# A change to a kernel

A Trainium2 kernel in raw Bass. Each change is traced through the code before it is run; then its result is given, and at the end why.

## The inputs

From the reference program:

~~~python
D_MODEL = 1024
BATCH = 1
SEQ = 256
DEPTH = 1
HEAD_DIM = 64
N_Q_HEADS = 8
N_KV_HEADS = 2
Q_PER_KV = N_Q_HEADS // N_KV_HEADS
ATTN_WIDTH = N_Q_HEADS * HEAD_DIM
KV_WIDTH = N_KV_HEADS * HEAD_DIM
WINDOW = 128
ATTN_BLOCK = WINDOW
ROPE_THETA = 10000.0
CONV_WIDTH = D_MODEL - ATTN_WIDTH
CONV_K = 3
IN_PROJ_WIDTH = ATTN_WIDTH + 2 * KV_WIDTH + 3 * CONV_WIDTH
SPLITS = (ATTN_WIDTH, ATTN_WIDTH + KV_WIDTH, ATTN_WIDTH + 2 * KV_WIDTH,
          ATTN_WIDTH + 2 * KV_WIDTH + CONV_WIDTH, ATTN_WIDTH + 2 * KV_WIDTH + 2 * CONV_WIDTH)
PEER_HEADS = 8
PEER_KEYS = 128
PEER_EXPERTS = PEER_KEYS * PEER_KEYS
PEER_TOPK = 16
PEER_QDIM = 256
PEER_HALF = PEER_QDIM // 2
PEER_CHUNK = 128
N_MOD = 6
EPS = 1e-6
NEG = -1e30
N_META = 16
S5_WIDTH = D_MODEL // 2
S5_GROUP = 16
S5_GROUPS = S5_WIDTH // S5_GROUP
S5_STATE = 64
DT_MIN = 1e-3
DT_MAX = 1e-1
M_HEADS = 4
M_DK = D_MODEL // 8
M_DV = D_MODEL // 4
M_QK_WIDTH = M_HEADS * M_DK
M_V_WIDTH = M_HEADS * M_DV
M_CHUNK = 64
def setup_inputs(seed=0):
    out = dict(first_inputs(seed))
    for name, value in second_inputs(seed + 1).items():
        if name != "x":
            out[name + "_2"] = value
    return out
def setup_inputs(seed=0):
    import zlib
    import numpy as np
    out = dict(_drawn_inputs(seed))
    spreads = {}
    factors = {'norm1_g': 6.857,
     'q_norm_g': 8.0,
     'k_norm_g': 8.0,
     'sinks': 64.0,
     'attn_out_g': 8.0,
     'conv_out_g': 8.0,
     'norm2_g': 8.0,
     'peer_wq': 3.906,
     'peer_subkeys': 3.933,
     'peer_u': 4.337,
     'peer_v': 3.873,
     'qk_conv_b_2': 8.0,
     's5_lambda_re_2': 64.0,
     's5_lambda_im_2': 58.248,
     's5_log_dt_2': 60.952,
     's5_b_re_2': 64.0,
     's5_b_im_2': 64.0,
     's5_c_re_2': 64.0,
     's5_c_im_2': 64.0,
     'm_norm_g_2': 7.803,
     'ln1_b_2': 2.681,
     'b_up_2': 4.607,
     'ln2_b_2': 2.759}
    for name, (base, spread) in spreads.items():
        noise = np.random.default_rng([zlib.crc32(name.encode()), seed]).standard_normal(out[name].shape)
        drawn = base * np.exp(spread * noise) if base else spread * noise
        out[name] = __import__('jax').numpy.asarray(drawn.astype(out[name].dtype))
    for name, factor in factors.items():
        out[name] = (out[name] * factor).astype(out[name].dtype)
    return out
~~~

## The kernel

This version passes the check below. Parts that the changes do not touch are left out, as marked.

~~~python
from contextlib import ExitStack
import math
import numpy as np
import concourse.bass as bass
from concourse import mybir
ALU = mybir.AluOpType
ACT = mybir.ActivationFunctionType
F32 = mybir.dt.float32
U32 = mybir.dt.uint32
I32 = mybir.dt.int32
X = mybir.AxisListType.X
P = 128
D = 1024
KD = D // P
SEQ = 256
TT = SEQ // P
META = 16
LEN = META + SEQ
HD = 64
NQ, NKV = 8, 2
QPK = NQ // NKV
AW = NQ * HD
QKW = (NQ + NKV) * HD
CW = D - AW
CT = CW // P
# ... lines 26 to 29 left out
HEADS, KEYS, TOPK = 8, 128, 16
# ... lines 31 to 33 left out
MH, DK, DV = 4, 128, 256
# ... lines 35 to 42 left out
RING = 3
CHUNK = 4096
GW = 12
# ... lines 46 to 52 left out
SUM_BANK = 2
WQB_AT = {2 * _i: _i for _i in range(8)}
WQ_AT = {17: 8, 20: 9, 23: 10, 26: 11, 36: 12, 39: 13, 42: 14, 45: 15}
SCORE_AT = {15: [(0, 1), (1, 1)], 28: [(2, 0), (2, 1)], 47: [(3, 0), (3, 1)]}
ADA_AT = {52: 10, 56: 11}
PACK = [("c", KD), ("conv_w", 3 * CT), ("conv_g", CT), ("b_uqk", 12), ("qk_w", 32), ("qk_b", 8),
        ("lam_re", SI), ("lam_im", SI), ("s5_d", 4), ("b_up", FF // P)]
PACK_AT, PACK_W = {}, 0
for _name, _w in PACK:
    PACK_AT[_name] = (PACK_W, PACK_W + _w)
# ... lines 63 to 84 stand in the diff
    ada(10, 12)
    by_tile = [(nm + str(t), m) for t in range(TT) for nm in ("u", "q2", "k2") for m in range(4)]
    for nm, c in (("u", U0), ("q2", Q0), ("k2", K0)):
        add("in2", "w_in_2", c, 512, gs=by_tile if nm == "k2" else [])
    for n in range(2):
        add("in2", "w_in_2", V0 + 512 * n, 512, gs=[("v2", 3 * n + t) for t in range(3)])
    for nm, c in (("o2", O0), ("gs", GS0), ("gm", GM0)):
        for n in range(2):
            add("in2", "w_in_2", c + 512 * n, 512, gs=[(nm, TT * n + t) for t in range(TT)])
    for n in range(2):
        add("glu", "s5_w_glu_2", D * n, D, kt=4, gs=[("glu", 4 * n + i) for i in range(4)])
    for n in range(2):
        add("mo", "m_w_out_2", 512 * n, 512, gs=[("mo", TT * n + t) for t in range(TT)])
    for n in range(2):
        add("wo", "w_o_2", 512 * n, 512, gs=[("wo", TT * n + t) for t in range(TT)])
    for n in range(8):
# ... lines 101 to 109 stand in the diff
NARROW = {("wq", _i): (0, 1) for _i in range(8, HP)}
NARROW.update({("wqb", _i): (0, 1) for _i in range(8)})
# ... lines 112 to 114 left out
GROUP_BANK, GROUP_USE = {}, {}
# ... lines 116 to 125 left out
def build(nc, T, out):
    with ExitStack() as ctx:
        def sb(name, shape, dt=F32):
            return ctx.enter_context(nc.sbuf_tensor(name, shape, dt))
        def sem(name):
            return ctx.enter_context(nc.semaphore(name))
# ... lines 132 to 136 left out
        ring = sb("weight_ring", [P, RING, CHUNK])
        xres = sb("xres", [P, TT, D])
        featT = sb("featT", [P, KD, LEN])
        hbuf = sb("hbuf", [P, TT, D])
        modr = sb("modr", [P, 6 * D])
        wk = sb("work", [P, 8704])
        G = sb("gathered", [P, GW * D])
        vec = sb("vectors", [P, 4 * D])
        pack = sb("pack", [P, PACK_W])
        ident = sb("ident", [P, P])
# ... lines 147 to 155 left out
        uT = sb("uT", [P, 4, LEN])
# ... lines 157 to 170 left out
        col2 = sb("mlstm_cols", [P, 52])
        psum = ctx.enter_context(nc.psum_tensor("psum", [P, 8, 512], F32))
# ... lines 173 to 188 stand in the diff
        junk_n2 = wk[:, 3072:4096]
        ada_part = vec[:, 2816:3840].rearrange("p (s n) -> p s n", s=2)
        rp = wk[:, 2304:3584].rearrange("p (n a b) -> p n a b", n=2, b=HD // 2)
        A1, A2, attn_g = vec[:, 0:D], vec[:, D:2 * D], vec[:, 2 * D:2 * D + AW]
        qg, kg = vec[:, 2560:2624], vec[:, 2624:2688]
        sinks = vec[:, 2688:2696]
        shift1, scale1, gate1, shift2, scale2, gate2 = (modr[:, D * i:D * (i + 1)] for i in range(6))
# ... lines 196 to 209 left out
        sc = wk[:, 0:4096].rearrange("p (t b a k) -> p t b a k", t=TT, b=4, a=4)
# ... lines 211 to 239 left out
        gs = G[:, 5132:7180].rearrange("p (t n) -> p t n", t=TT)
# ... lines 241 to 246 left out
        PT = wk[:, 0:3072].rearrange("p (b h n) -> p b h n", b=3, h=MH)
        hm = wk[:, 3072:5120].rearrange("p (t n) -> p t n", t=TT)
        tmp2 = wk[:, 5120:7168].rearrange("p (t n) -> p t n", t=TT)
        ffT = wk[:, 0:8192].rearrange("p (k n) -> p k n", k=FF // P)
# ... lines 251 to 257 stand in the diff
        turn_read = sem("turn_read")
        u_full = [sem(f"u_full{i}") for i in range(NU)]
        v_full = [sem(f"v_full{i}") for i in range(NV)]
        S_ = {}
        def flag(name):
            if name not in S_:
                S_[name] = sem(name)
            return S_[name]
        def group_wait(eng, name, i):
            g = (name, i)
            eng.wait_ge(bank_full[GROUP_BANK[g]], GROUP_USE[g] + 1)
        def bank_of(name, i):
            return psum[:, GROUP_BANK[(name, i)], :]
        def read_out(ins, name, i):
            ins.then_inc(bank_free[GROUP_BANK[(name, i)]], 1)
        block = ctx.enter_context(nc.Block())
        ss, sd, rs = (st[:, 2 * i:2 * i + 2] for i in range(3))
        qss, qrs = st[:, 12:32], st[:, 32:52]
        rmax, esink, den4 = st[:, 52:56], st[:, 56:60], st[:, 60:64]
        c_act = st[:, 64:72]
        eps_c, ln_eps_c = st[:, 72:73], st[:, 73:74]
# ... lines 279 to 283 left out
        css = wk[:, 3584:3840]
        lr, th, thk, thc, mag, cosv, sinv, lbr, lbi, fr, fi, n2, ta, tb, ts_ = (
# ... lines 286 to 297 stand in the diff
        turns += [("ada", i, 0) for i in (10, 11)]
        turns += [("meta", 0, q) for q in range(2)]
# ... lines 300 to 303 left out
        for nm in ("hm", "mix", "hb"):
            turns += [(nm, t, q) for t in range(TT) for q in range(2)]
        turn_no = {u: n for n, u in enumerate(turns)}
        def turn_bank(*u):
            return psum[:, 4 + turn_no[u] % 2, :]
        def turn_wait(eng, *u):
            eng.wait_ge(turned, turn_no[u] + 1)
        def turn_read_wait(eng, *u):
            eng.wait_ge(turn_read, turn_no[u] + 1)
        def read_wait(eng, name, i):
            g = (name, i)
            eng.wait_ge(bank_free[GROUP_BANK[g]], GROUP_USE[g] + 1)
# ... lines 316 to 321 left out
        def rowvec(name, lo, hi):
            return T[name][lo:hi].partition_broadcast(P)
# ... lines 324 to 341 stand in the diff
                        sp.dma_start(dst, rowvec(name, 0, D)).then_inc(flag("in_ln0"), 16)
                    sp.dma_start(xmeta, T["meta_tokens_2"]).then_inc(flag("in_ln0"), 16)
                    sp.dma_start(bc_raw, T["s5_bc"]).then_inc(flag("in_bc"), 16)
# ... lines 345 to 351 stand in the diff
                            flag("in_bias2"), 16)
            for t in range(TT):
                sp.wait_ge(flag("fin_ready"), t + 1)
                sp.dma_start(out[t * P:(t + 1) * P, :], fin[:, t, :]).then_inc(flag("stored"), 16)
            sp.wait_ge(flag("stored"), 16 * TT)
        @block.gpsimd
        def _(pool):
# ... lines 359 to 401 left out
            def gather_v(e):
# ... lines 403 to 408 stand in the diff
                ).then_inc(v_full[slot], 16)
# ... lines 410 to 414 left out
            for t in range(3):
                for n in range(2):
                    read_wait(pool, "v2", 3 * n + t)
# ... lines 418 to 422 left out
            for i, (nm, dst) in enumerate((("o2", otok), ("gs", gs), ("gm", gm))):
                for j in range(2 * TT):
                    read_wait(pool, nm, j)
# ... lines 426 to 435 left out
        def _(pe):
            used = [0]
            def begin_turn(*u):
                if turn_no[u] >= 2:
                    pe.wait_ge(turn_read, turn_no[u] - 1)
                return turn_bank(*u)
            def transpose_tile(name, t, src, rows_=P, ready=None):
                for q in range(2):
                    bank = begin_turn(name, t, q)
                    if ready and q == 0:
                        pe.wait_ge(*ready)
                    for j in range(4):
                        k = 4 * q + j
                        last = pe.transpose(bank[:, j * rows_:(j + 1) * rows_],
                                            src[:, k * P:(k + 1) * P], ident[0:rows_, 0:rows_])
                    last.then_inc(turned, 1)
# ... lines 452 to 460 stand in the diff
                    pe.wait_ge(bank_free[bank], use)
                for k in range(kt):
# ... lines 463 to 466 left out
                last.then_inc(bank_full[bank], 1)
            def by_token(name, i, t, w, src, n=512, col=0, kt=KD, base=0, m=P, mid=None):
                group(name, i, lambda k: src[:, k, base + t * P:base + t * P + m],
                      lambda k: w[:, k, col:col + n], kt, m, n, mid)
# ... lines 471 to 478 stand in the diff
                        k = 2 * j + c
                        last = pe.matmul(bank[32 * j:32 * j + 32, :],
                                         c_act[:, k:k + 1].broadcast_to([P, 32]),
                                         w[:, k, :], start=(c == 0), stop=(c == 1))
                last.then_inc(turned, 1)
            def ada_sum(i):
                turn_read_wait(pe, "ada", i, 0)
                group("ada", i, lambda k: quarter_rows[:, :], lambda k: ada_part[:, i % 2, :], 1, P, 512)
# ... lines 487 to 493 left out
            def tile_by_tile(name, src, ready, products, turn=None, before=None):
# ... lines 495 to 501 left out
                for t in range(TT):
# ... lines 503 to 506 left out
                    turn_read_wait(pe, name, t, units - 1)
# ... lines 508 to 515 left out
            def first_chunk(name, ready, nm):
                w = next_chunk()
                transpose_tile(name, 0, hbuf[:, 0, :], ready=(flag(ready), 1))
                turn_read_wait(pe, name, 0, 1)
                for t in range(TT):
                    lo, hi = t * P, (t + 1) * P
                    for m in range(4):
                        bank, use = GROUP_BANK[(nm, m)], GROUP_USE[(nm, m)]
                        if t == 0:
                            pe.wait_ge(bank_free[bank], use)
# ... lines 526 to 530 left out
                        if t:
                            last.then_inc(bank_full[bank], 1)
# ... lines 533 to 564 stand in the diff
                    bank = begin_turn("P", t, 2 * s + b)
                    for j in range(QPK):
# ... lines 567 to 572 stand in the diff
                        last = pe.matmul(psum[:, 6, j * HD:(j + 1) * HD], pT[:, b, j, :],
# ... lines 574 to 611 stand in the diff
                for j in range(4):
                    last = pe.transpose(bank[:, j * P:(j + 1) * P], attn[:, t, j * P:(j + 1) * P],
                                        ident[:, :])
                last.then_inc(turned, 1)
            def score_step(b, t):
                bank = begin_turn("sc", t, b)
                for j in range(4):
                    last = pe.matmul(bank[:, j * KEYS:(j + 1) * KEYS],
                                     qpT[:, t, 4 * b + j, :], skT[:, 4 * b + j, :],
# ... lines 621 to 635 stand in the diff
            for a in range(4):
                by_feature("wqa", a, wq_w[0], a, 0, P)
            pe.wait_ge(flag("in_sk"), 16)
# ... lines 639 to 644 stand in the diff
                by_feature("wqa", a, wq_w[1], a % 4, 0, P)
            for a in range(4, 8):
                read_wait(pe, "wqa", a)
            score_step(1, 0)
            transpose_tile("h2", 1, hbuf[:, 1, :], ready=(flag("h2_ready"), 2))
            turn_read_wait(pe, "h2", 1, 1)
# ... lines 651 to 660 left out
            def tile_columns(nm, t):
                if t == 0:
                    in2_chunks[nm] = next_chunk()
# ... lines 664 to 670 stand in the diff
                    a = WQB_AT[e]
                    by_feature("wqb", a, wq_w[a // 4], a % 4, P, SEQ)
# ... lines 673 to 677 left out
                for b, t in SCORE_AT.get(e, ()):
                    for a in range(4 * b, 4 * b + 4):
                        read_wait(pe, "wqb" if b < 2 else "wq", a)
# ... lines 681 to 686 left out
            for e in range(EXPERTS):
                sum_expert(EXPERTS + e)
                if e == 40:
                    transpose_tile("meta", 0, xmeta, rows_=META, ready=(flag("meta_ready"), 1))
                    transpose_tile("h0", 0, hbuf[:, 0, :], ready=(flag("h0_ready"), 1))
                    turn_read_wait(pe, "h0", 0, 1)
# ... lines 693 to 870 left out
            for n in range(8):
# ... lines 872 to 882 left out
                last.then_inc(flag("down_used"), 1)
        @block.scalar
        def _(act):
            def load(dst, src, name):
                act.dma_start(dst, src).then_inc(flag(name), 16)
# ... lines 888 to 896 left out
            act.activation(c_act, pk("c"), ACT.Silu).then_inc(flag("c_act"), 1)
            def root(dst, src, n, eps, name):
                act.activation(dst, src, ACT.Sqrt, scale=1.0 / n, bias=eps).then_inc(flag(name), 1)
            def row_root(src, t, scratch, n, name):
                act.activation(scratch, src, ACT.Square, accum_out=ss[:, t:t + 1])
                act.drain()
                root(sd[:, t:t + 1], ss[:, t:t + 1], n, eps_c, name)
                act.drain()
            def read_turn(dst, src, *u, func=None, **kw):
                turn_wait(act, *u)
                ins = act.activation(dst, src, func, **kw) if func else act.copy(dst, src)
                ins.then_inc(turn_read, 1)
            def read_ada(i):
                if i >= 2:
                    group_wait(act, "ada", i - 2)
                read_turn(ada_part[:, i % 2, :], turn_bank("ada", i, 0), "ada", i, 0)
            act.wait_ge(flag("in_x"), 16)
            act.wait_ge(flag("consts"), 1)
            for t in range(TT):
                row_root(xres[:, t, :], t, junk_a, D, "n1_sd")
# ... lines 917 to 925 left out
            def read_group(dst, name, i, n=512, m=P, func=None, **kw):
                group_wait(act, name, i)
                src = bank_of(name, i)[0:m, 0:n]
                ins = act.activation(dst, src, func, **kw) if func else act.copy(dst, src)
# ... lines 930 to 935 stand in the diff
            load(skT, T["subkeys"], "in_sk")
# ... lines 937 to 957 stand in the diff
            def unit_exp(unit):
                nk = P * (unit // NKV + 1)
                act.wait_ge(flag("S_shifted"), unit + 1)
                act.activation(S[:, :, 0:nk], S[:, :, 0:nk], ACT.Exp)
                act.activation(esink, esink, ACT.Exp).then_inc(flag("exp_done"), 1)
            def read_unit(unit):
                t, s = unit // NKV, unit % NKV
                for b in range(t + 1):
# ... lines 966 to 992 stand in the diff
            def read_scores(b, t):
# ... lines 994 to 999 left out
            def read_queries(name, a, t):
# ... lines 1001 to 1010 stand in the diff
                read_queries("wqa", a, 0)
# ... lines 1012 to 1020 left out
            def weigh_expert(e):
# ... lines 1022 to 1027 left out
                act.activation(wgt[:, col:col + 1], gel[:, col:col + 1], ACT.Copy,
                               scale=expert_gate[:, r % 2, k:k + 1])
# ... lines 1030 to 1032 left out
                act.activation(diag[:, e % 8, :], ident[:, :], ACT.Copy,
                               scale=wgt[:, col:col + 1]).then_inc(flag("diag_full"), 1)
            def ln_root(t, name, rows_=P, at=None):
                act.wait_ge(flag(name + "_var"), t + 1)
                at = t if at is None else at
                act.activation(sd[0:rows_, t:t + 1], mv[0:rows_, at, 1:2], ACT.Sqrt,
                               bias=ln_eps_c[0:rows_, :]).then_inc(flag(name + "_sd"), 1)
            def read_columns(nm, t, m):
# ... lines 1041 to 1046 left out
                group_wait(act, nm + str(t), m)
# ... lines 1048 to 1219 left out
        def _(dve):
            def tt(o, a, b, op):
                return dve.tensor_tensor(o, a, b, op)
# ... lines 1223 to 1226 left out
            def stt(o, a, s, b, op0=ALU.mult, op1=ALU.add):
                return dve.scalar_tensor_tensor(out=o, in0=a, scalar=s, in1=b, op0=op0, op1=op1)
# ... lines 1229 to 1261 left out
            def add_mod(i):
                group_wait(dve, "ada", i)
                if i == 0:
                    dve.wait_ge(flag("in_mod"), 16)
                if i == 4:
                    dve.wait_ge(flag("in_mod2"), 16)
                sl = modr[:, 512 * i:512 * (i + 1)]
                read_out(tt(sl, sl, bank_of("ada", i), ALU.add), "ada", i)
# ... lines 1270 to 1279 left out
            def modulated(t, gain, shift, name):
                stt(hbuf[:, t, :], xres[:, t, :], rs[:, t:t + 1], gain, ALU.mult, ALU.mult)
                dve.drain()
                tt(hbuf[:, t, :], hbuf[:, t, :], shift, ALU.add).then_inc(flag(name), 1)
# ... lines 1284 to 1305 stand in the diff
                dve.drain()
                tt(v[:, 0:NQ, :], v[:, 0:NQ, :], over(qg, 1, NQ), ALU.mult)
# ... lines 1308 to 1317 left out
                for lo, at, op in ((0, 0, ALU.subtract), (32, 10, ALU.add)):
                    a, b = (rp[:, i, at:at + NQ, :].rearrange("p (s j) d -> p s j d", s=NKV)
                            for i in range(2))
# ... lines 1321 to 1332 stand in the diff
            def convolve():
                w = pk("conv_w").rearrange("p (k m) -> p k m", k=3)
                for m in range(CT):
                    ts(cy[:, m, :], hp[:, m, 0:SEQ], w[:, 0, m:m + 1])
                for k in (1, 2):
# ... lines 1338 to 1354 stand in the diff
                if t == 0:
                    dve.wait_ge(flag("in_vec2"), 32)
                stt(attn[:, t, :], attn[:, t, :], rs[:, t:t + 1], attn_g, ALU.mult,
                    ALU.mult).then_inc(flag("attn_normed"), 1)
            def unit_softmax(unit):
# ... lines 1360 to 1362 left out
                dve.wait_ge(flag("S_full"), unit + 1)
# ... lines 1364 to 1373 left out
            def unit_divide(unit):
                t, s = unit // NKV, unit % NKV
                dve.wait_ge(flag("exp_done"), unit + 1)
                dve.tensor_reduce(den4, S[:, :, 0:P * (t + 1)], X, ALU.add)
                dve.drain()
# ... lines 1379 to 1416 stand in the diff
                part = junk_x[:, n, :]
                read_out(tt(part, bank_of("out1", i), gate1[:, 512 * n:512 * (n + 1)], ALU.mult),
                         "out1", i)
                dve.drain()
# ... lines 1421 to 1431 stand in the diff
                t, b = r // 4, r % 4
                heads, halves = range(h0, h1), range(2 * h0, 2 * h1)
                hs, cols = slice(h0, h1), slice(TOPK * h0, TOPK * h1)
                if i == 0:
                    turn_read_wait(dve, "sc", t, b)
# ... lines 1437 to 1490 left out
                elif i == 19:
                    stt(expert_idx[:, r % 2, cols], pick[:, 0, cols], float(KEYS),
                        pick[:, 1, cols]).then_inc(flag("idx_ready"), 1)
# ... lines 1494 to 1518 left out
                    route_piece(r + 2, k)
# ... lines 1520 to 1525 stand in the diff
            def variance(src, t, name, rows_=P, at=None):
                at = t if at is None else at
# ... lines 1528 to 1531 left out
                dve.bn_aggr(mv[0:rows_, at, :], bn[0:rows_, t, :, :]).then_inc(flag(name + "_var"), 1)
            def normalise(dst, src, t, g, b, name, ready=None, rows_=P, at=None):
                at = t if at is None else at
# ... lines 1535 to 1892 left out
            def residual(src, t, half):
                sl = slice(512 * half, 512 * (half + 1))
                last = stt(xres[:, t, sl], hbuf[:, t, sl], ALPHA, src)
                dve.drain()
                dve.bn_stats(bn[:, t, half, :], xres[:, t, sl])
                return last
# ... lines 1899 to 1969 left out
~~~

## The check

Each version is built for the chip and then run in the instruction-level simulator with its race detector on. The run must end, and the outputs must be finite and agree with the reference within bounds. A version can fail by a data race, a semaphore race, a deadlock, NaN or inf, wrong values, a read of memory that it has not written, or a refusal by the build. The simulator fills memory that was never written with NaN and refuses most reads of bytes that still belong to an earlier tile. The race detector takes semaphore waits and drains, with what follows from them, as order. Queue order serves between TensorE's matmuls and transposes, except in the row-tile case below; on another engine it does not order a compute instruction's write after an earlier compute instruction's read, whatever the distance. It also counts as data races, when nothing orders them, two engines on one PSUM bank and 32-partition quadrant, reads included; two matmuls from different row tiles of one tiling mode into one bank and quadrant; and two Pool instructions in which different Q7 cores both read or both write the same 16 partitions, the cores being counted from each operand's start partition. A wait on an engine's compute instruction covers its earlier compute instructions. Most reads of SBUF or PSUM bytes last written under another tensor's name are refused, padding included.

## Change 1, to the kernel above

~~~diff
--- before.py
+++ after.py
@@ -63,22 +63,32 @@
     PACK_W += _w
 U0, Q0, K0, V0, O0, IF0, GS0, GM0 = 0, 512, 1024, 1536, 2560, 3584, 3592, 4616
 def plan():
-    chunks, groups = [], []
-    def add(name, w, c, n, k0=0, kt=KD, gs=()):
+    chunks, groups, lasts = [], [], []
+    def add(name, w, c, n, k0=0, kt=KD, gs=(), last=None):
         chunks.append((name, w, k0, kt, c, n))
         groups.append(list(gs))
-    def ada(lo, hi):
+        lasts.append(last or (gs[-1] if gs else None))
+    def ada(lo, hi, summed=True):
         for i in range(lo, hi):
-            add("ada", "ada_w", 512 * i, 512, gs=[("ada", i)])
+            add("ada", "ada_w", 512 * i, 512, gs=[("ada", i)] if summed else [], last=("ada", i))
+    def conv(j, nm):
+        add("in1", "w_in", 768 + 512 * j, 512, gs=[(nm, m) for m in range(4)])
     ada(0, 4)
     add("in1", "w_in", 0, 512, gs=[("q1", t) for t in range(TT)])
     add("in1", "w_in", 512, 256, gs=[("kv1", t) for t in range(TT)])
-    for j, nm in enumerate(("cb", "cc", "cu")):
-        add("in1", "w_in", 768 + 512 * j, 512, gs=[(nm, m) for m in range(4)])
-    ada(4, 10)
-    add("out1", "w_out", 0, 512, gs=[("out1", 0), ("out1", 2), ("out1", 1)])
-    add("out1", "w_out", 512, 512, gs=[("wqa", m) for m in range(4)] + [("out1", 3)])
-    add("wq", "peer_wq", 0, 512, gs=[("wqa", 4 + m) for m in range(4)] + [("wqb", m) for m in range(4)])
+    ada(4, 5)
+    conv(1, "cc")
+    ada(5, 6)
+    conv(2, "cu")
+    ada(8, 9)
+    conv(0, "cb")
+    ada(9, 10)
+    ada(6, 8, summed=False)
+    add("out1", "w_out", 0, 512, gs=[("out1", 0)], last=("out1", 1))
+    add("out1", "w_out", 512, 512, gs=[("out1", 2), ("ada", 6), ("ada", 7)], last=("out1", 3))
+    add("wq", "peer_wq", 0, 512, last=("wqb", 3),
+        gs=[("wqa", m) for m in range(4)] + [("out1", 1), ("out1", 3)]
+        + [("wqa", 4 + m) for m in range(4)] + [("wqb", m) for m in range(4)])
     add("wq", "peer_wq", 512, 512, gs=[("wqb", 4 + m) for m in range(4)])
     for n in (2, 3):
         add("wq", "peer_wq", 512 * n, 512, gs=[("wq", 4 * n + m) for m in range(4)])
@@ -101,9 +111,13 @@
         add("up", "w_up_2", 512 * n, 512, gs=[("up", 4 * n + m) for m in range(4)])
     for n in range(8):
         add("down", "w_down_2", 0, D, k0=4 * n, kt=4, gs=[])
-    return chunks, groups
-CHUNKS, GROUPS = plan()
-LAST_USE = {i: gs[-1] for i, gs in enumerate(GROUPS) if gs}
+    return chunks, groups, lasts
+CHUNKS, GROUPS, LASTS = plan()
+LAST_USE = {i: last for i, last in enumerate(LASTS) if last}
+FRONT = 1 + max(i for i, last in enumerate(LASTS) if last == ("out1", 1))
+SLOT = [c % (RING + 1) if c < FRONT else (c - 1) % RING for c in range(len(CHUNKS))]
+TURN = [SLOT[:c].count(SLOT[c]) for c in range(len(CHUNKS))]
+BEFORE = [max((b for b in range(c) if SLOT[b] == SLOT[c]), default=None) for c in range(len(CHUNKS))]
 LAST_ADA = max(i for i, c in enumerate(CHUNKS) if c[0] == "ada")
 for _i, _nm in enumerate(("u1", "q21", "k21")):
     LAST_USE[LAST_ADA + 1 + _i] = (_nm, 3)
@@ -173,16 +187,16 @@
         def pk(name):
             a, b = PACK_AT[name]
             return pack[:, a:b]
-        qkv = G[:, 1024:2560].rearrange("p (t n) -> p t n", t=TT)
-        qkr = G[:, 2560:3840].rearrange("p (t n) -> p t n", t=TT)
-        S = G[:, 3840:4864].rearrange("p (j k) -> p j k", j=QPK)
-        pT = G[:, 4864:5888].rearrange("p (b j q) -> p b j q", b=2, j=QPK)
-        qT = G[:, 5888:6912].rearrange("p (t j q) -> p t j q", t=TT, j=QPK)
-        kT = G[:, 6912:7168]
-        attn = G[:, 7168:8192].rearrange("p (t n) -> p t n", t=TT)
-        cbT = G[:, 8192:9216].rearrange("p (m n) -> p m n", m=CT)
-        hp = G[:, 9216:10248].rearrange("p (m n) -> p m n", m=CT)
-        cy = G[:, 10248:11272].rearrange("p (m n) -> p m n", m=CT)
+        hp = G[:, 0:1032].rearrange("p (m n) -> p m n", m=CT)
+        qkv = G[:, 1032:2568].rearrange("p (t n) -> p t n", t=TT)
+        qkr = G[:, 2568:3848].rearrange("p (t n) -> p t n", t=TT)
+        S = G[:, 3848:4872].rearrange("p (j k) -> p j k", j=QPK)
+        pT = G[:, 4872:5896].rearrange("p (b j q) -> p b j q", b=2, j=QPK)
+        qT = G[:, 5896:6920].rearrange("p (t j q) -> p t j q", t=TT, j=QPK)
+        attn = G[:, 6920:7944].rearrange("p (t n) -> p t n", t=TT)
+        slots = [ring[:, _s, :] for _s in range(RING)] + [G[:, 8192:12288]]
+        cy = uT[:, :, 0:SEQ]
+        kT = wk[:, 3840:4096]
         junk = wk[:, 0:1280]
         junk_a = wk[:, 1280:2304]
         junk_x = wk[:, 2048:3072].rearrange("p (s n) -> p s n", s=2)
@@ -251,7 +265,7 @@
         m_norm, ln1_g, ln1_b = vec[:, 0:D], vec[:, D:2 * D], vec[:, 2 * D:3 * D]
         ln2_g, ln2_b = modr[:, 0:D], modr[:, D:2 * D]
         fin = G[:, 0:2048].rearrange("p (t n) -> p t n", t=TT)
-        ring_full = [sem(f"ring_full{i}") for i in range(RING)]
+        ring_full = [sem(f"ring_full{i}") for i in range(RING + 1)]
         bank_full = [sem(f"bank_full{i}") for i in range(8)]
         bank_free = [sem(f"bank_free{i}") for i in range(8)]
         turned = sem("turned")
@@ -286,12 +300,11 @@
             s5c[:, i, :] for i in range(15))
         turns = [("ada", i, 0) for i in range(4)]
         turns += [("h1", t, q) for t in range(TT) for q in range(2)]
-        turns += [("qT", t, 0) for t in range(TT)] + [("kT", 0, 0)]
-        turns += [("P", 0, 0), ("P", 0, 2)]
-        turns += [("ada", i, 0) for i in (4, 5, 6)] + [("P", 1, 0), ("P", 1, 1), ("ada", 7, 0)]
-        turns += [("ada", i, 0) for i in (8, 9)] + [("css", 0, 0), ("P", 1, 2), ("P", 1, 3)]
-        turns += [("m", t, 0) for t in range(TT)]
-        turns += [("h2", 0, q) for q in range(2)] + [("sc", 0, 0), ("sc", 0, 1)]
+        turns += [("ada", 4, 0), ("qT", 0, 0), ("kT", 0, 0), ("ada", 5, 0), ("P", 0, 0)]
+        turns += [("qT", 1, 0), ("kT", 1, 0), ("P", 0, 2), ("ada", 8, 0), ("P", 1, 0), ("P", 1, 1)]
+        turns += [("css", 0, 0), ("ada", 9, 0), ("m", 0, 0), ("P", 1, 2), ("P", 1, 3)]
+        turns += [("ada", 6, 0), ("ada", 7, 0)] + [("h2", 0, q) for q in range(2)]
+        turns += [("sc", 0, 0), ("m", 1, 0), ("sc", 0, 1)]
         turns += [("h2", 1, q) for q in range(2)]
         for e in sorted(SCORE_AT):
             turns += [("sc", t, b) for b, t in SCORE_AT[e]]
@@ -324,18 +337,19 @@
         @block.sync
         def _(sp):
             for c, (_, w, k0, kt, col, n) in enumerate(CHUNKS):
-                if c >= RING:
-                    name, i = LAST_USE.get(c - RING, ("down", 0))
+                b = BEFORE[c]
+                if b in LAST_USE:
+                    name, i = LAST_USE[b]
                     if name == "ada":
                         turn_wait(sp, "ada", i, 0)
-                    elif c - RING in LAST_USE:
-                        group_wait(sp, *LAST_USE[c - RING])
                     else:
-                        sp.wait_ge(flag("down_used"), c - RING - (len(CHUNKS) - 8) + 1)
-                dst = ring[:, c % RING, 0:kt * n].rearrange("p (k n) -> p k n", k=kt)
+                        group_wait(sp, name, i)
+                elif b is not None:
+                    sp.wait_ge(flag("down_used"), b - (len(CHUNKS) - 8) + 1)
+                dst = slots[SLOT[c]][:, 0:kt * n].rearrange("p (k n) -> p k n", k=kt)
                 src = T[w].rearrange("(k p) n -> p k n", p=P)[:, k0:k0 + kt, col:col + n]
-                sp.dma_start(dst, src).then_inc(ring_full[c % RING], 16)
-                if c == LAST_ADA + RING:
+                sp.dma_start(dst, src).then_inc(ring_full[SLOT[c]], 16)
+                if c == LAST_ADA + 3:
                     turn_read_wait(sp, "sc", TT - 1, 3)
                     group_wait(sp, "ada", 11)
                     for dst, name in ((ln0_g, "ln0_g_2"), (ln0_b, "ln0_b_2")):
@@ -345,7 +359,7 @@
                     for i, lo in ((2, GS0), (3, GM0)):
                         sp.dma_start(vec[:, D * i:D * (i + 1)], rowvec("b_in_2", lo, lo + D)).then_inc(
                             flag("in_bias2"), 16)
-                if c == LAST_ADA + RING + 1:
+                if c == LAST_ADA + 4:
                     sp.wait_ge(flag("h0_ready"), TT)
                     for i, lo in ((0, V0), (1, O0)):
                         sp.dma_start(vec[:, D * i:D * (i + 1)], rowvec("b_in_2", lo, lo + D)).then_inc(
@@ -403,6 +417,10 @@
                 r, k, slot = e // ROUTE, e % ROUTE, e % NV
                 if e >= NV:
                     pool.wait_ge(flag("expert_summed"), e - NV + 1)
+                if e == 1:
+                    turn_wait(pool, "m", 1, 0)
+                if e == 3:
+                    group_wait(pool, "out1", 1)
                 pool.indirect_dma_start(
                     v_rows[:, slot, :], None, T["peer_v"],
                     bass.IndirectOffsetOnAxis(ap=expert_idx[:, r % 2, k:k + 1], axis=0),
@@ -452,9 +470,9 @@
             def next_chunk():
                 c = used[0]
                 used[0] += 1
-                pe.wait_ge(ring_full[c % RING], 16 * (c // RING + 1))
+                pe.wait_ge(ring_full[SLOT[c]], 16 * (TURN[c] + 1))
                 kt, n = CHUNKS[c][3], CHUNKS[c][5]
-                return ring[:, c % RING, 0:kt * n].rearrange("p (k n) -> p k n", k=kt)
+                return slots[SLOT[c]][:, 0:kt * n].rearrange("p (k n) -> p k n", k=kt)
             def group(name, i, lhs, rhs, kt, m, n, mid=None):
                 bank, use = GROUP_BANK[(name, i)], GROUP_USE[(name, i)]
                 if use:
@@ -471,8 +489,8 @@
             def by_feature(name, i, w, m, lo, hi):
                 group(name, i, lambda k: w[:, k, m * P:(m + 1) * P], lambda k: featT[:, k, lo:hi],
                       KD, P, hi - lo)
-            def ada(i):
-                w = next_chunk()
+            def ada(i, w=None):
+                w = next_chunk() if w is None else w
                 bank = begin_turn("ada", i, 0)
                 for j in range(4):
                     for c in range(2):
@@ -533,32 +551,27 @@
                     if t == 0:
                         turn_read_wait(pe, name, 1, 1)
             tile_by_tile("h1", hbuf, "h1_ready", [("q1", lambda t: t, 512), ("kv1", lambda t: t, 256)])
-            for nm in ("cb", "cc"):
-                w = next_chunk()
-                for m in range(4):
-                    by_feature(nm, m, w, m, 0, SEQ)
-            pe.wait_ge(flag("rope_done"), 1)
-            for t in range(TT):
+            def turn_rotated(t):
+                pe.wait_ge(flag("rope_done"), t + 1)
                 bank = begin_turn("qT", t, 0)
                 for j in range(QPK):
                     last = pe.transpose(bank[:, j * P:(j + 1) * P],
                                         qkr[:, t, j * P:(j + 1) * P], ident[:, :])
                 last.then_inc(turned, 1)
-            bank = begin_turn("kT", 0, 0)
-            for t in range(TT):
-                last = pe.transpose(bank[:, t * P:(t + 1) * P], qkr[:, t, AW:QKW], ident[:, :])
-            last.then_inc(turned, 1)
+                bank = begin_turn("kT", t, 0)
+                pe.transpose(bank[:, 0:P], qkr[:, t, AW:QKW], ident[:, :]).then_inc(turned, 1)
             def unit_scores(unit):
                 t, s = unit // NKV, unit % NKV
                 nk = P * (t + 1)
                 if unit:
                     pe.wait_ge(flag("O_read"), unit)
+                turn_read_wait(pe, "kT", t, 0)
                 for j in range(QPK):
                     last = pe.matmul(psum[:, 6 + j // 2, (j % 2) * 256:(j % 2) * 256 + nk],
                                      qT[64 * s:64 * s + 64, t, j, :], kT[64 * s:64 * s + 64, 0:nk],
                                      start=True, stop=True)
                 last.then_inc(flag("S_full"), 1)
-            def unit_values(unit):
+            def unit_turn(unit):
                 t, s = unit // NKV, unit % NKV
                 pe.wait_ge(flag("exp_done"), unit + 1)
                 for b in range(t + 1):
@@ -567,6 +580,8 @@
                         last = pe.transpose(bank[:, j * P:(j + 1) * P],
                                             S[:, j, b * P:(b + 1) * P], ident[:, :])
                     last.then_inc(turned, 1)
+            def unit_values(unit):
+                t, s = unit // NKV, unit % NKV
                 turn_read_wait(pe, "P", t, 2 * s + t)
                 for j in range(QPK):
                     for b in range(t + 1):
@@ -574,38 +589,49 @@
                                          qkv[:, b, QKW + s * HD:QKW + (s + 1) * HD],
                                          start=(b == 0), stop=(b == t))
                 last.then_inc(flag("O_full"), 1)
+            def conv_in(nm, m, w):
+                by_feature(nm, m, w, m, 0, SEQ)
+            ada(4)
             w = next_chunk()
-            turn_read_wait(pe, "kT", 0, 0)
+            conv_in("cc", 0, w)
+            conv_in("cc", 1, w)
+            turn_rotated(0)
+            ada_sum(4)
+            conv_in("cc", 2, w)
             unit_scores(0)
-            by_feature("cu", 0, w, 0, 0, SEQ)
-            by_feature("cu", 1, w, 1, 0, SEQ)
+            conv_in("cc", 3, w)
+            ada(5)
+            unit_turn(0)
+            w = next_chunk()
+            conv_in("cu", 0, w)
+            ada_sum(5)
             unit_values(0)
+            conv_in("cu", 1, w)
+            turn_rotated(1)
             unit_scores(1)
-            by_feature("cu", 2, w, 2, 0, SEQ)
-            by_feature("cu", 3, w, 3, 0, SEQ)
+            conv_in("cu", 2, w)
+            unit_turn(1)
+            conv_in("cu", 3, w)
             unit_values(1)
+            ada(8)
+            w = next_chunk()
+            conv_in("cb", 0, w)
+            ada_sum(8)
             unit_scores(2)
-            ada(4)
-            ada(5)
-            ada_sum(4)
-            ada(6)
-            ada_sum(5)
+            conv_in("cb", 1, w)
+            conv_in("cb", 2, w)
+            unit_turn(2)
+            conv_in("cb", 3, w)
             unit_values(2)
-            ada(7)
-            ada_sum(6)
-            unit_scores(3)
-            ada(8)
-            ada_sum(7)
-            ada(9)
-            ada_sum(8)
             bank = begin_turn("css", 0, 0)
             pe.wait_ge(flag("conv_sq"), 1)
             for m in range(CT):
                 last = pe.matmul(bank[:, 0:SEQ], ones[:, :], hp[:, m, 0:SEQ],
                                  start=(m == 0), stop=(m == CT - 1))
             last.then_inc(turned, 1)
+            unit_scores(3)
+            ada(9)
             ada_sum(9)
-            unit_values(3)
             def turn_attention(t):
                 bank = begin_turn("m", t, 0)
                 pe.wait_ge(flag("attn_normed"), t + 1)
@@ -621,15 +647,18 @@
                                      start=True, stop=True)
                 last.then_inc(turned, 1)
             turn_attention(0)
+            ada_w = {i: next_chunk() for i in (6, 7)}
+            w_out = [next_chunk()]
             pe.wait_ge(flag("conv_merged"), 1)
             turn_read_wait(pe, "m", 0, 0)
-            w_out = [next_chunk()]
             by_token("out1", 0, 0, w_out[0], featT)
+            unit_turn(3)
             w_out.append(next_chunk())
-            by_token("out1", 2, 0, w_out[1], featT)
-            turn_attention(1)
-            turn_read_wait(pe, "m", 1, 0)
-            by_token("out1", 1, 1, w_out[0], featT)
+            by_token("out1", 2, 0, w_out[1], featT, mid=lambda: unit_values(3))
+            ada(6, ada_w[6])
+            ada(7, ada_w[7])
+            ada_sum(6)
+            ada_sum(7)
             transpose_tile("h2", 0, hbuf[:, 0, :], ready=(flag("h2_ready"), 1))
             turn_read_wait(pe, "h2", 0, 1)
             wq_w = {0: next_chunk()}
@@ -639,6 +668,10 @@
             for a in range(4):
                 read_wait(pe, "wqa", a)
             score_step(0, 0)
+            turn_attention(1)
+            pe.wait_ge(flag("conv_merged"), 2)
+            turn_read_wait(pe, "m", 1, 0)
+            by_token("out1", 1, 1, w_out[0], featT)
             by_token("out1", 3, 1, w_out[1], featT)
             wq_w[1] = next_chunk()
             for a in range(4, 8):
@@ -664,7 +697,9 @@
                 lo, hi = tile_range(t)
                 for m in range(4):
                     by_feature(nm + str(t), m, in2_chunks[nm], m, lo, hi)
-            read_wait(pe, "out1", 3)
+            for t in range(TT):
+                read_wait(pe, "out1", TT * 1 + t)
+            read_wait(pe, "out1", 1)
             for e in range(EXPERTS):
                 sum_expert(e)
                 if e in WQB_AT:
@@ -930,6 +965,21 @@
                 read_out(ins, name, i)
             for t in range(TT):
                 to_features("h1", t, t * P)
+            def read_heads(t):
+                read_group(qkv[:, t, 0:AW], "q1", t)
+                read_group(qkv[:, t, AW:768], "kv1", t, n=256)
+            def head_roots(t):
+                act.wait_ge(flag("qk_ss"), t + 1)
+                at = slice(10 * t, 10 * t + 10)
+                root(qrs[:, at], qss[:, at], HD, eps_c, "qk_sd")
+            def read_rotated(t):
+                src = turn_bank("qT", t, 0).rearrange("p (j n) -> p j n", j=QPK)
+                read_turn(qT[:, t, :, :], src, "qT", t, 0)
+                read_turn(kT[:, t * P:(t + 1) * P], turn_bank("kT", t, 0)[:, 0:P], "kT", t, 0)
+            def read_gate(m):
+                read_group(hp[:, m, 2:2 + SEQ], "cc", m, n=SEQ)
+            read_heads(0)
+            head_roots(0)
             load(modr[:, 2 * D:], rowvec("ada_b", 2 * D, 6 * D), "in_mod2")
             load(A2, rowvec("norm2_g", 0, D), "in_vec2")
             load(attn_g, rowvec("attn_out_g", 0, AW), "in_vec2")
@@ -937,21 +987,13 @@
             load(w_if[:, :, :], T["w_if"], "in_if")
             load(b_if[:, :], T["b_if"], "in_if")
             load(s5_dt[:, :], T["log_dt"], "in_dt")
-            for t in range(TT):
-                read_group(qkv[:, t, 0:AW], "q1", t)
-            for t in range(TT):
-                read_group(qkv[:, t, AW:768], "kv1", t, n=256)
-            for m in range(CT):
-                read_group(cbT[:, m, :], "cb", m, n=SEQ)
-                if m == 1:
-                    act.wait_ge(flag("qk_ss"), 1)
-                    root(qrs, qss, HD, eps_c, "qk_sd")
-            for m in range(CT):
-                read_group(hp[:, m, 2:2 + SEQ], "cc", m, n=SEQ)
-            for t in range(TT):
-                src = turn_bank("qT", t, 0).rearrange("p (j n) -> p j n", j=QPK)
-                read_turn(qT[:, t, :, :], src, "qT", t, 0)
-            read_turn(kT, turn_bank("kT", 0, 0)[:, 0:SEQ], "kT", 0, 0)
+            read_heads(1)
+            read_ada(4)
+            head_roots(1)
+            read_gate(0)
+            read_gate(1)
+            read_rotated(0)
+            read_gate(2)
             def read_attention(t):
                 src = turn_bank("m", t, 0).rearrange("p (j n) -> p j n", j=4)
                 read_turn(featT[:, 0:4, t * P:(t + 1) * P], src, "m", t, 0)
@@ -966,27 +1008,23 @@
                     src = turn_bank("P", t, 2 * s + b).rearrange("p (j n) -> p j n", j=QPK)
                     read_turn(pT[:, b, :, :], src, "P", t, 2 * s + b)
             unit_exp(0)
+            read_gate(3)
+            read_ada(5)
             read_unit(0)
+            read_rotated(1)
             unit_exp(1)
             read_unit(1)
-            read_ada(4)
-            read_ada(5)
+            read_ada(8)
             unit_exp(2)
-            read_ada(6)
             read_unit(2)
+            read_turn(css, turn_bank("css", 0, 0)[:, 0:SEQ], "css", 0, 0, func=ACT.Sqrt,
+                      scale=1.0 / CW, bias=eps_c)
             act.wait_ge(flag("attn_done"), 1)
             row_root(attn[:, 0, :], 0, junk_a[:, 0:AW], AW, "at_sd")
-            read_ada(7)
-            read_ada(8)
+            read_ada(9)
+            read_attention(0)
             unit_exp(3)
-            read_ada(9)
-            read_turn(css, turn_bank("css", 0, 0)[:, 0:SEQ], "css", 0, 0, func=ACT.Sqrt,
-                      scale=1.0 / CW, bias=eps_c)
             read_unit(3)
-            read_attention(0)
-            act.wait_ge(flag("attn_done"), 2)
-            row_root(attn[:, 1, :], 1, junk_a[:, 0:AW], AW, "at_sd")
-            read_attention(1)
             def keep_rows(t):
                 act.wait_ge(flag("h2_ready"), t + 1)
                 act.copy(h2_rows[t], hbuf[:, t, :]).then_inc(flag("h2_kept"), 1)
@@ -1001,10 +1039,15 @@
                 read_group(qpT[:, t, a, :], name, a, n=P)
             act.wait_ge(flag("x1_ready"), 1)
             row_root(xres[:, 0, :], 0, junk_n2, D, "n2_sd")
+            read_ada(6)
+            read_ada(7)
+            act.wait_ge(flag("attn_done"), 2)
+            row_root(attn[:, 1, :], 1, junk_a[:, 0:AW], AW, "at_sd")
             to_features("h2", 0, 0)
             for a in range(4):
                 read_queries("wqa", a, 0)
             read_scores(0, 0)
+            read_attention(1)
             keep_rows(0)
             softmax_exp(0)
             for a in range(4, 8):
@@ -1284,22 +1327,19 @@
             for t in range(TT):
                 modulated(t, A1, shift1, "h1_ready")
             dve.wait_ge(flag("in_vec"), 16 * 3)
+            dve.wait_ge(flag("rope_tab"), 1)
             for t in range(TT):
                 read_wait(dve, "q1", t)
                 read_wait(dve, "kv1", t)
-            for t in range(TT):
-                sq = junk[:, 0:QKW]
+                at = slice(10 * t, 10 * t + 10)
+                sq = junk[:, QKW * t:QKW * (t + 1)]
                 tt(sq, qkv[:, t, 0:QKW], qkv[:, t, 0:QKW], ALU.mult)
                 dve.drain()
-                dve.tensor_reduce(qss[:, 10 * t:10 * t + 10],
-                                  sq.rearrange("p (h d) -> p h d", d=HD), X, ALU.add)
-                dve.drain()
-            dve.engine_nop().then_inc(flag("qk_ss"), 1)
-            dve.wait_ge(flag("qk_sd"), 1)
-            dve.reciprocal(qrs, qrs)
-            dve.wait_ge(flag("rope_tab"), 1)
-            dve.drain()
-            for t in range(TT):
+                dve.tensor_reduce(qss[:, at], sq.rearrange("p (h d) -> p h d", d=HD), X, ALU.add)
+                dve.drain().then_inc(flag("qk_ss"), 1)
+                dve.wait_ge(flag("qk_sd"), t + 1)
+                dve.reciprocal(qrs[:, at], qrs[:, at])
+                dve.drain()
                 v = qkv[:, t, 0:QKW].rearrange("p (h d) -> p h d", d=HD)
                 o = qkr[:, t, :].rearrange("p (h d) -> p h d", d=HD)
                 tt(v, v, over(qrs[:, 10 * t:10 * t + 10], 2, HD), ALU.mult)
@@ -1321,12 +1361,9 @@
                     tt(oq[:, :, :, lo:lo + 32], a, b, op)
                     tt(o[:, NQ:10, lo:lo + 32], rp[:, 0, at + NQ:at + 10, :],
                        rp[:, 1, at + NQ:at + 10, :], op)
-                dve.drain()
-            dve.engine_nop().then_inc(flag("rope_done"), 1)
-            for m in range(CT):
+                dve.drain().then_inc(flag("rope_done"), 1)
+            def gate_convolution(m):
                 read_wait(dve, "cc", m)
-                read_wait(dve, "cb", m)
-            def gate_convolution(m):
                 group_wait(dve, "cu", m)
                 sl = hp[:, m, 2:2 + SEQ]
                 read_out(tt(sl, sl, bank_of("cu", m)[:, 0:SEQ], ALU.mult), "cu", m)
@@ -1338,17 +1375,23 @@
                     dve.drain()
                     for m in range(CT):
                         stt(cy[:, m, :], hp[:, m, k:k + SEQ], w[:, k, m:m + 1], cy[:, m, :])
-                dve.drain()
-                tt(cy, cy, cbT, ALU.mult)
-                dve.drain()
-                tt(hp[:, :, 0:SEQ], cy, cy, ALU.mult).then_inc(flag("conv_sq"), 1)
-            def merge_convolution():
-                turn_read_wait(dve, "css", 0, 0)
-                dve.reciprocal(css, css)
+            def finish_convolution():
                 dve.drain()
                 for m in range(CT):
-                    last = stt(featT[:, CT + m, 0:SEQ], cy[:, m, :], pk("conv_g")[:, m:m + 1], css,
-                               ALU.mult, ALU.mult)
+                    group_wait(dve, "cb", m)
+                    read_out(tt(cy[:, m, :], cy[:, m, :], bank_of("cb", m)[:, 0:SEQ], ALU.mult), "cb", m)
+                    dve.drain()
+                    last = tt(hp[:, m, 0:SEQ], cy[:, m, :], cy[:, m, :], ALU.mult)
+                last.then_inc(flag("conv_sq"), 1)
+            def merge_convolution(t):
+                if t == 0:
+                    turn_read_wait(dve, "css", 0, 0)
+                cols = slice(t * P, (t + 1) * P)
+                dve.reciprocal(css[:, cols], css[:, cols])
+                dve.drain()
+                for m in range(CT):
+                    last = stt(featT[:, CT + m, cols], cy[:, m, cols], pk("conv_g")[:, m:m + 1],
+                               css[:, cols], ALU.mult, ALU.mult)
                 last.then_inc(flag("conv_merged"), 1)
             def attention_norm(t):
                 inverse_root("at", t)
@@ -1379,38 +1422,41 @@
                 tt(den4, den4, esink, ALU.add)
                 dve.drain()
                 dve.reciprocal(den4, den4)
+            def unit_out(unit):
+                t, s = unit // NKV, unit % NKV
                 dve.drain()
                 dve.wait_ge(flag("O_full"), unit + 1)
                 tt(attn[:, t, 256 * s:256 * s + 256].rearrange("p (j d) -> p j d", j=QPK),
                    psum[:, 6, 0:256].rearrange("p (j d) -> p j d", j=QPK),
                    over(den4, 2, HD), ALU.mult).then_inc(flag("O_read"), 1)
                 turn_read_wait(dve, "P", t, 2 * s + t)
+            add_mod(4)
             unit_softmax(0)
             unit_divide(0)
             gate_convolution(0)
+            add_mod(5)
+            unit_out(0)
             gate_convolution(1)
             unit_softmax(1)
             unit_divide(1)
-            dve.drain().then_inc(flag("attn_done"), 1)
             gate_convolution(2)
             gate_convolution(3)
+            unit_out(1)
+            dve.drain().then_inc(flag("attn_done"), 1)
+            convolve()
+            add_mod(8)
             unit_softmax(2)
-            convolve()
-            add_mod(4)
-            add_mod(5)
             unit_divide(2)
+            finish_convolution()
+            unit_out(2)
+            merge_convolution(0)
             attention_norm(0)
-            add_mod(6)
+            merge_convolution(1)
             unit_softmax(3)
-            add_mod(7)
-            add_mod(8)
-            merge_convolution()
             add_mod(9)
             dve.drain()
             stt(A2, scale2, 1.0, A2, ALU.add, ALU.mult)
             unit_divide(3)
-            dve.drain().then_inc(flag("attn_done"), 1)
-            attention_norm(1)
             def residual(t, n):
                 i = TT * n + t
                 group_wait(dve, "out1", i)
@@ -1421,11 +1467,16 @@
                 sl = xres[:, t, 512 * n:512 * (n + 1)]
                 return tt(sl, sl, part, ALU.add)
             residual(0, 0)
+            unit_out(3)
+            dve.drain().then_inc(flag("attn_done"), 1)
             residual(0, 1).then_inc(flag("x1_ready"), 1)
             inverse_root("n2", 0)
-            modulated(0, A2, shift2, "h2_ready")
-            residual(1, 0)
+            stt(hbuf[:, 0, :], xres[:, 0, :], rs[:, 0:1], A2, ALU.mult, ALU.mult)
+            add_mod(6)
+            add_mod(7)
             dve.drain()
+            tt(hbuf[:, 0, :], hbuf[:, 0, :], shift2, ALU.add).then_inc(flag("h2_ready"), 1)
+            attention_norm(1)
             def route_piece(n, i):
                 r = 0 if n < 2 else n - 1
                 h0, h1 = (n, n + 1) if n < 2 else (0, 2)
@@ -1520,6 +1571,7 @@
             for i in range(ROUTE_PIECES):
                 route_piece(0, i)
                 dve.drain()
+            residual(1, 0)
             residual(1, 1).then_inc(flag("x1_ready"), 1)
             inverse_root("n2", 1)
             modulated(1, A2, shift2, "h2_ready")
~~~

### Trace

1. Hunks in order.
- `plan()`: adds `lasts`. The order becomes ada 4, cc, ada 5, cu, ada 8, cb, ada 9, then the ada 6 and 7 chunks with no groups. Groups ("ada",6) and ("ada",7) move behind ("out1",2).
- Tables `LAST_USE`, `FRONT`, `SLOT`, `TURN`, `BEFORE`: four ring slots up to `FRONT`, three afterwards.
- Views: `hp`, `qkv`, `qkr`, `S`, `pT`, `qT`, `attn` move inside G. Slot 3 is `G[:, 8192:12288]`, `cy` lies in `uT`, `kT` in `wk[:, 3840:4096]`, and `cbT` is gone.
- `ring_full`: four semaphores. `turns`: new order.
- sync: waits through `BEFORE`, and constants become `LAST_ADA + 3` and `+ 4`.
- gpsimd: `gather_v` gains waits at e == 1 and e == 3.
- TensorE: `next_chunk` uses `SLOT`/`TURN`; `ada` takes `w`; rotation goes per tile; `unit_turn` is split from `unit_values`; the order is new; the `out1` reads before the experts change.
- ScalarE: new order of `read_heads`, `head_roots`, `read_rotated`, `read_gate`, `read_ada`, units and roots.
- VectorE: per-tile norm and rope, `finish_convolution` from PSUM, per-tile merge, `unit_out`, moved `add_mod` and `residual`.

2. Turn numbers. ada 0 to 3 take 0 to 3 and h1 takes 4 to 7. Then ada 4 = 8, qT0 = 9, kT0 = 10, ada 5 = 11, P(0,0) = 12, qT1 = 13, kT1 = 14, P(0,2) = 15, ada 8 = 16, P(1,0) = 17, P(1,1) = 18, css = 19, ada 9 = 20, m0 = 21, P(1,2) = 22, P(1,3) = 23, ada 6 = 24, ada 7 = 25. Do the TensorE `begin_turn` calls follow this? `ada(4)`, `turn_rotated(0)`, `ada(5)`, `unit_turn(0)`, `turn_rotated(1)`, `unit_turn(1)`, `ada(8)`, `unit_turn(2)`, css, `ada(9)`, `turn_attention(0)`, `unit_turn(3)`, `ada(6)`, `ada(7)`: the same order. ScalarE's `read_turn` calls also run in it. Turn order alone causes no fault.

3. Ring slots: LAST of the four-slot front is `("out1", 1)`. Chunks 0 to 3 are ada 0 to 3 in slots 0 to 3; chunk 4 reuses slot 0 after `turn_wait(sp, "ada", 0, 0)`. Chunk 6 is ada 4 (slot 2), 7 is cc (3), 8 is ada 5 (0), 9 is cu (1), 10 is ada 8 (2), 11 is cb (3), 12 is ada 9 (0), 13 and 14 are ada 6 and 7 (1, 2), 15 is `out1` 0 (3). `FRONT` is 16, and chunk 16 gets (16-1)%3 = 0, after ada 9. `TURN` counts earlier loads in the same slot, so `16 * (TURN[c] + 1)` is right. Chunk 10 waits for ada 4's turn, which is available early.

4. Views in space. `hp` ends at 1032, `qkv` at 2568, `qkr` at 3848, `S` at 4872, `pT` at 5896, `qT` at 6920 and `attn` at 7944, all below slot 3 at 8192. GW * D is 12288, so slot 3 ends exactly at G's end. `kT` starts at 3840, where `css` ends. `sq` takes 0:640 and 640:1280 of `junk`. None of these views overlap one another.

5. The ada staging buffer. `ada_part` has two halves and `read_ada` is not in any hunk:
`if i >= 2: group_wait(act, "ada", i - 2)`
followed by the copy into `ada_part[:, i % 2, :]`. The hunk offset is +33 at the last TensorE hunk, which itself adds two lines, and +35 at the next ScalarE hunk, so nothing changed between them. Before the change the sums ran 4, 5, 6, 7, 8, 9, so i - 2 was always the previous user of the half. Now the sequence is 4, 5, 8, 9, 6, 7.

6. First trips. `read_ada(4)` waits for sum 2 and `read_ada(5)` for sum 3, both in the front part; they close if those sums are issued there, which the unchanged startup (partly left out) did. `ada_sum(4)` stands after `ada(4)` and waits for turn_read 9, which `read_ada(4)` gives. `ada_sum(5)` waits for 12, which `read_ada(5)` gives.

7. Middle trip. Does ScalarE reach `read_ada(8)`? `unit_exp(0)` needs `S_shifted`, which `unit_softmax(0)` provides after `add_mod(4)`. VectorE passes `add_mod(5)` through `ada_sum(5)`, and `unit_values(0)` releases `unit_out(0)`. Then `turn_rotated(1)`, `unit_scores(1)` and `unit_turn(1)` proceed, and ScalarE finishes P(0,2), bringing `turn_read` to 16. It then runs `read_ada(8)`.

8. `read_ada(8)` executes `group_wait(act, "ada", 6)`, that is `bank_full[GROUP_BANK[("ada", 6)]] >= GROUP_USE[("ada", 6)] + 1`. Can that count be met without sum 6? `group` adds one to `bank_full` per group and waits on `bank_free` up to `use`, so `GROUP_USE` is the number of earlier groups on the bank. In the plan ("ada",6) comes after ("out1",2). The final increment is sum 6's own. The code computing `GROUP_BANK` is left out, but every assignment for which `group` works gives this meaning.

9. Where is sum 6 issued? On TensorE after `ada(8)`, cb 0, `ada_sum(8)`, `unit_scores(2)`, and so on up to `ada(6, ada_w[6])`, `ada(7, ada_w[7])`, `ada_sum(6)`. `ada_sum(8)` begins with `turn_read_wait(pe, "ada", 8, 0)`, which needs `turn_read` at 17. Only ScalarE's `read_turn` increments appear for these turns; 16 have been made, and the 17th is inside `read_ada(8)` behind its wait.

10. The cycle is therefore closed: ScalarE waits for sum 6, and TensorE stands at `ada_sum(8)` waiting for ScalarE's read of ada 8. VectorE stops at `add_mod(8)`, or earlier. No other engine in the printed lines supplies either count. This does not depend on timing.

11. A related question: `read_ada(6)` waits for sum 4 while its half was last used by ada 8. The printed `read_ada` has no wait for sum 8 there. `turned` for ada 6 comes from a later TensorE instruction than sum 8, and a wait on an engine's compute instruction covers its earlier compute instructions, so this closes through `turn_wait`.

12. Remaining places. `finish_convolution` drains before writing `hp`, and reads `cb` after `group_wait`. `unit_scores` reads `kT` after `turn_read_wait`, and unit 1 reads columns 0:128 while ScalarE writes 128:256. `merge_convolution` increments twice, matching waits 1 and 2. `conv_sq` precedes css. In `gather_v` the waits at e == 1 and e == 3 depend on `v_rows` offsets that are left out.

13. Weighing. The certain fault is the stale `i - 2` in `read_ada` against the new order 4, 5, 8, 9, 6, 7. It stops ScalarE at its 17th turn read and TensorE at `ada_sum(8)` on every schedule. No race was found in the printed lines ahead of it. The forecast is a deadlock.

Verdict before the run: it deadlocks (chance of passing: 3 in 100).

### Result

The version deadlocked.

~~~text
DeadlockException: Deadlock detected!
simulate(): machine quiescent with 7 timeline(s) still parked — deadlock:
  Core 0: PE waits for ACT, ACT waits for PE.
  Core 0: PE is stuck at I-2606 (EventSemaphore, just before kernel.py:481): turn_read (Sem121) is 16 and must be >= 17. ACT I-5539 (TensorCopy, kernel.py:942) would add 1, but comes 1 instruction after I-5538, where ACT is stuck; 49 more instructions would add to it.
  Core 0: ACT is stuck at I-5538 (EventSemaphore, just before kernel.py:942): bank_full2 (Sem106) is 4 and must be >= 7. PE I-2607 (Matmult, kernel.py:481) would add 1, but comes 1 instruction after I-2606, where PE is stuck; 24 more instructions would add to it.
  Core 0: PL is stuck at I-248 (RegisterMove, just before kernel.py:412): idx_ready (Sem142) is 0 and must be >= 1. DVE I-8164 (TensorScalarPtr, kernel.py:1271) would add 1, but comes 127 instructions after I-8015, where DVE is stuck; 8 more instructions would add to it.
  Core 0: DVE is stuck at I-8015 (TensorTensor, kernel.py:1265): bank_full2 (Sem106) is 4 and must be >= 5. PE I-2607 (Matmult, kernel.py:481) would add 1, but comes 1 instruction after I-2606, where PE is stuck; 24 more instructions would add to it.
  Core 0: SP is stuck at I-79 (DMACopy, kernel.py:351): bank_full2 (Sem106) is 4 and must be >= 6. PE I-2607 (Matmult, kernel.py:481) would add 1, but comes 1 instruction after I-2606, where PE is stuck; 24 more instructions would add to it.
~~~

## Trying a fix

Steps 8 to 10 found this fault: ACT wants `bank_full2` at 7, which is sum 6, while PE holds `turn_read` at 16 of 17 in `ada_sum(8)`. A repair must make `read_ada` wait for the sum that last used its half: 4 for 8, 5 for 9.

~~~diff
--- before.py
+++ after.py
@@ -942,7 +942,9 @@
                 ins = act.activation(dst, src, func, **kw) if func else act.copy(dst, src)
                 ins.then_inc(turn_read, 1)
+            half_user = {}
             def read_ada(i):
-                if i >= 2:
-                    group_wait(act, "ada", i - 2)
+                if i % 2 in half_user:
+                    group_wait(act, "ada", half_user[i % 2])
+                half_user[i % 2] = i
                 read_turn(ada_part[:, i % 2, :], turn_bank("ada", i, 0), "ada", i, 0)
             act.wait_ge(flag("in_x"), 16)
~~~

Reading ada 8 now waits for sum 4, already issued, so the 17th turn read arrives and sum 8 follows. Ada 9, 6 and 7 wait for sums 5, 8 and 9, each issued before its turn; 10 waits for 6. The order of turns, banks and ring slots after this point closes on paper. The risk is what the deadlock hid: reused views of G and `wk`, and the left-out gathers and routing. A pass is more likely than not. Chance of passing: 75 in 100.

The patched version passed the check.

The run confirms the patch, which cures the fault; the patched version was not run on a chip. Nothing of the change is given up, and the printed lines show no other place to mend. "A repair must make `read_ada` wait" is too strong: for slices 6 to 9 the `turn_wait` covers that sum, issued before the turn in the printed TensorE order. That the first reads go through `read_ada` is likely; those calls are left out.

## Why change 1 failed

The deciding rule comes from the code and the message: a wait may not need an increment that stands behind another engine's wait for an increment that the waiter has still to make. Before the change the slices were read in ascending order, so `i - 2` named the previous user of the half, whose sum was issued ahead. A chip would hang too, since the Trainium skill's page on debugging hangs names unsatisfiable semaphore waits as a cause. A chip was not run.

The trace in hindsight. The forecast of a deadlock was right. Steps 5, 8, 9 and 10 decided it, and they hold. Step 6 rested on the partly left-out startup, and step 8 on the left-out computation of `GROUP_BANK`; the message bears both out, since ACT got past its earlier reads and waits on a bank's count. Step 10's "or earlier" is settled as the wait for sum 8. The `gather_v` doubt in step 12 was not reached in the failing run; the patched version keeps those lines and passes the check.

To carry over. When a change reorders indexed work over a double buffer, check each wait that names the previous user by index arithmetic such as `i - 2`: in the new order the previous user must still be covered, by this wait or by another, and the wait must not name work that is queued behind a wait for the waiter.
